# A change to a kernel

A Trainium2 kernel in raw Bass. Each change is traced through the code before it is run; then its result is given, and at the end why.

## The inputs

From the reference program:

~~~python
D_MODEL = 1024
BATCH = 1
SEQ = 512
DEPTH = 2
DEC_BATCH = 8
DEC_SEQ = 1
PAST_LEN = 1024
PAGE_SIZE = 128
ROPE_THETA = 10000.0
LN_EPS = 1e-5
NEG_INF = -1e30
ALPHA = (2 * DEPTH) ** 0.25
BETA = (8 * DEPTH) ** -0.25
N_EVEN = (DEPTH + 1) // 2
N_ODD = DEPTH // 2
WINDOW = 128
SWA_HEADS = 8
SWA_KV_HEADS = 2
SWA_HEAD_DIM = 64
SWA_GROUP = SWA_HEADS // SWA_KV_HEADS
RET_HEADS = 8
RET_DK = 64
RET_DV = 64
RET_CHUNK = 128
SWA_Q_W = SWA_HEADS * SWA_HEAD_DIM
SWA_KV_W = SWA_KV_HEADS * SWA_HEAD_DIM
RET_QK_W = RET_HEADS * RET_DK
RET_V_W = RET_HEADS * RET_DV
EVEN_SPLITS = (SWA_Q_W, SWA_KV_W, SWA_KV_W, RET_QK_W, RET_QK_W, RET_V_W, RET_V_W)
EVEN_IN_W = SWA_Q_W + 2 * SWA_KV_W + 2 * RET_QK_W + 2 * RET_V_W
EVEN_OUT_W = SWA_Q_W + RET_V_W
MLA_HEADS = 8
MLA_Q_RANK = 256
MLA_KV_RANK = 128
MLA_NOPE = 64
MLA_ROPE = 32
MLA_V = 64
MLA_IN_W = MLA_Q_RANK + MLA_KV_RANK + MLA_ROPE
MLA_ROW_W = MLA_KV_RANK + MLA_ROPE
Q_BLOCK = 128
N_MEM = 256
MEM_HEADS = 4
MOE_TOP_K = 2
~~~

The reference program's inputs, by name, type and shape:

~~~text
x_prompt: float32 [1, 512, 1024]
x_sample: float32 [8, 1, 1024]
mem_prompt: float32 [1, 256, 1024]
cache_swa_k: float32 [1, 8, 128, 2, 64]
cache_swa_v: float32 [1, 8, 128, 2, 64]
state_ret: float32 [1, 8, 8, 64, 64]
cache_mla: float32 [1, 80, 128, 160]
page_table: int32 [8, 8]
cache_mem_k: float32 [2, 8, 256, 4, 64]
cache_mem_v: float32 [2, 8, 256, 4, 64]
w_in_even: float32 [1, 1024, 2816]
swa_sink: float32 [1, 8]
ret_gn_g: float32 [1, 512]
ret_gn_b: float32 [1, 512]
w_out_even: float32 [1, 1024, 1024]
w_in_odd: float32 [1, 1024, 416]
mla_q_norm: float32 [1, 256]
mla_kv_norm: float32 [1, 128]
w_uq: float32 [1, 256, 768]
w_uk: float32 [1, 128, 8, 64]
w_uv: float32 [1, 128, 8, 64]
w_out_odd: float32 [1, 512, 1024]
w_mem_q: float32 [2, 1024, 256]
w_mem_k: float32 [2, 1024, 256]
w_mem_v: float32 [2, 1024, 256]
w_mem_o: float32 [2, 256, 1024]
moe_w_group: float32 [2, 1024, 4]
moe_b_group: float32 [2, 4]
moe_w_router: float32 [2, 1024, 16]
moe_b_router: float32 [2, 16]
moe_w_in: float32 [2, 16, 1024, 512]
moe_w_out: float32 [2, 16, 256, 1024]
ln_g: float32 [2, 3, 1024]
ln_b: float32 [2, 3, 1024]
~~~

## The kernel

This version passes the check below. Parts that the changes do not touch are left out, as marked.

~~~python
from contextlib import ExitStack
import numpy as np
import concourse.bass as bass
from concourse import mybir
F32 = mybir.dt.float32
I32 = mybir.dt.int32
U32 = mybir.dt.uint32
ALU = mybir.AluOpType
ACT = mybir.ActivationFunctionType
AX = mybir.AxisListType
P = 128
D = 1024
KD = D // P
SEQ = 512
DB = 8
T = SEQ + DB
HALF = T // 2
NT = 5
ROWS = [128, 128, 128, 128, 8]
PAST = 1024
DEPTH = 2
ALPHA = (2 * DEPTH) ** 0.25
# ... lines 23 to 28 left out
SLOTS = 5
ARENA = 21300
PIECE = 2048
EXTRA_SLOTS = 4
# ... lines 33 to 38 stand in the diff
def tile_cols(t):
    return slice(t * P, t * P + ROWS[t])
def shape_constants():
    f = np.float32
# ... lines 43 to 81 left out
    small[:, LIMITS:LIMITS + STEPS] = CAP * np.arange(1, STEPS + 1)
# ... lines 83 to 87 left out
    before = np.arange(NE)[None, :] < np.arange(NE)[:, None]
    route[:, 2:4] = before.reshape(1, 2, P)
    return {
        "c_ident": np.eye(P, dtype=f),
# ... lines 92 to 177 left out
def decoder_step(nc, io, outs):
# ... lines 179 to 183 left out
    W = []
# ... lines 185 to 221 left out
    for n, (name, src, shape, last) in enumerate(W):
        slots = range(SLOTS + EXTRA_SLOTS if name[0] in ("wi", "wo") else SLOTS)
        slot = min(slots, key=lambda q: J[W[held[q][-1]][3]] if q in held else -1)
        before = held.setdefault(slot, [])
# ... lines 226 to 229 left out
    with ExitStack() as ctx:
        def sb(name, shape, dt=F32):
            return ctx.enter_context(nc.sbuf_tensor(name, shape, dt))
        def sem(name):
            return ctx.enter_context(nc.semaphore(name))
        PS = ctx.enter_context(nc.psum_tensor("PS", [P, 4, 1024], F32))
        ring = sb("ring", [P, SLOTS, PIECE])
        x = sb("x", [P, NT, D])
        xT = sb("xT", [P, KD, T])
        oT = xT
        ident = sb("ident", [P, P])
# ... lines 241 to 247 left out
        lnc = sb("lnc", [P, 3 * DEPTH, 2, KD])
# ... lines 249 to 270 left out
        rms = sb("rms", [P, 2, 4])
# ... lines 272 to 297 left out
        S = part(4, 64)
# ... lines 299 to 325 left out
        xsT = part(2, KD, CAP)
        ex = part(2, 2, CAP)
        actT = part(2, 2, CAP)
# ... lines 329 to 347 left out
        hot_place = part(2 * NT, CAP)
# ... lines 349 to 367 left out
        kvg = part(P)
        qg = part(2)
# ... lines 370 to 374 left out
        krp = part(16, P, at0=qn_at)
        srow = [part(1032, at0=0), part(1032, at0=qr_at - 512)]
        pTn = part(2, P, at0=1032)
        ctx_row = part(2, P, at0=1288)
# ... lines 379 to 395 stand in the diff
        spill_s = [{n: sem(f"spill{l}_{n}") for n in ("weights_in", "xs_in", "pe", "act", "dve", "y_out")} for l in range(DEPTH)]
        n_stored = [0]
        def pair(key):
            return PS[:, J[key] % 4, :]
        def full(eng, key):
            n = J[key]
            eng.wait_ge(pair_full[n % 4], n // 4 + 1)
        def free(ins, key):
            ins.then_inc(pair_free[J[key] % 4], 1)
# ... lines 405 to 410 stand in the diff
            size = int(np.prod(shape))
            at_ = ARENA - (SLOTS + EXTRA_SLOTS - slot) * PIECE
            v = ring[:, slot, 0:size] if slot < SLOTS else arena[:, at_:at_ + size]
# ... lines 414 to 437 left out
        SCALE = {"swa": 0.125, "mem0": 0.125, "mem1": 0.125, "mla": 96.0 ** -0.5}
        block = ctx.enter_context(nc.Block())
        @block.sync
# ... lines 441 to 450 stand in the diff
                name, src, shape, last = W[n]
                slot, use, before = PLACE[n]
                if before is not None:
                    full(sp, W[before][3])
                if slot >= SLOTS:
                    sp.wait_ge(s["x_ready"], NT * 3 * name[1] + 1)
                sp.dma_start(wview(name), src).then_inc(slot_landed[slot], 16)
            def spilled_weights(l, n):
                sem_ = spill_s[l]
                with spilled(sp, l):
                    for slot in range(3):
                        full(sp, W[max(m for m in range(n) if PLACE[m][0] == slot)][3])
                    for j in range(SPILL):
                        if j:
                            sp.wait_ge(sem_["pe"], 3 * j)
                        e = sp.value_load(spill[0:1, 1 + j:2 + j], min_val=0, max_val=NE - 1)
                        sp.dma_start(ring[:, 0:2, :].rearrange("p a (k n) -> p (a k) n", n=512),
                                     io["moe_w_in"][l, bass.ds(e, 1)].rearrange("o (k p) n -> p (o k) n", p=P)
                                     ).then_inc(sem_["weights_in"], 16)
                        sp.dma_start(ring[:, 2, :].rearrange("p (k n) -> p k n", k=2),
                                     io["moe_w_out"][l, bass.ds(e, 1)].rearrange("o (k p) n -> p (o k) n", p=P)
                                     ).then_inc(sem_["weights_in"], 16)
                    sp.wait_ge(sem_["pe"], 3 * SPILL)
            pages_before = WI[("out", 1, 0)]
            for n in range(len(W)):
                if W[n][0] == ("uk",):
                    spilled_weights(0, n)
                if n == pages_before:
                    sp.wait_ge(s["ptab_in"], 16)
                    sp.wait_ge(s["moe_done"], 1)
                    for b in range(DB):
                        for pg in range(NPAGE):
                            i = b * NPAGE + pg
                            r = sp.value_load(ptab[0:1, i:i + 1], min_val=0, max_val=79)
                            page = io["cache_mla"][0, bass.ds(r, 1)].rearrange("o p r -> p (o r)")
                            sp.dma_start(nat[:, i, :], page[:, 0:P]).then_inc(s["pages_in"], 16)
                            sp.dma_start(natr[:, 32 * i:32 * i + 32], page[:, P:ROW_W]).then_inc(s["pages_in"], 16)
# ... lines 488 to 490 left out
        def _(pool):
            step = [0]
            def load(dst, src, signal):
                pool.dma_start(dst, src).then_inc(s[signal], 16)
            def store(dst, src):
                pool.dma_start(dst, src).then_inc(s["stored"], 16)
                n_stored[0] += 1
            def load_ln(i):
                load(lnb[:, 0, :], io["ln_g"][i // 3, i % 3].partition_broadcast(P), "ln_in")
                load(lnb[:, 1, :], io["ln_b"][i // 3, i % 3].partition_broadcast(P), "ln_in")
            n_rstd = [0]
            def power(v):
                n_rstd[0] += 1
                pool.wait_ge(s["var_ready"], n_rstd[0])
                pool.tensor_tensor(v, v, small[0:v.shape[0], 36:36 + v.shape[1]], ALU.pow).then_inc(s["rstd_ready"], 1)
# ... lines 506 to 508 left out
            def gains(i, t):
                if t == 0:
                    pool.wait_ge(s["ln_in"], 32 * (i + 1))
                    if i % 3 == 1:
                        pool.wait_ge(s["x_out"], 16 * NT * (i // 3 + 1))
# ... lines 514 to 519 left out
            def dispatch(l):
                for t in range(NT):
                    pool.wait_ge(s["ln_norm"], NT * (3 * l + 1) + t + 1)
                    pool.dma_start(x_rows[t * P:t * P + ROWS[t], :], x[0:ROWS[t], t, :]).then_inc(s["x_out"], 16)
                pool.wait_ge(s["x_out"], 16 * NT * (l + 1))
# ... lines 525 to 566 left out
            load(lnc[:, :, :, :], io["ln_by_feature"], "lnc_in")
            pool.dma_start(y_rows.rearrange("(s b) d -> s b d", b=NB)[:, NE:, :], io["c_no_row"].to_broadcast([CAP, SPILL, D])
                           ).then_inc(s["no_rows"], 16)
            load(ptab[:, :], io["page_table"].rearrange("(o b) g -> o (b g)", o=1), "ptab_in")
            for l in range(DEPTH):
# ... lines 572 to 577 left out
            load(gng[:, 0, :], io["ret_gn_g"][0].partition_broadcast(P), "gn_in")
            load(gng[:, 1, :], io["ret_gn_b"][0].partition_broadcast(P), "gn_in")
            full(pool, ("mkT", 1))
            for dst, name in ((Kw, "cache_swa_k"), (Vw, "cache_swa_v")):
                load(dst[0:127, :, :], io[name][0, :, 1:128].rearrange("b s h d -> s b (h d)"), "cache_in")
            taken(pool, ("va",))
            taken(pool, ("kaTok",))
            for b in range(DB):
                load(Kw[127:128, b, :], sRs[b:b + 1, :], "newk_in")
                load(Vw[127:128, b, :], v_tok[b:b + 1, 4, 0:128], "newk_in")
            store(swa_k_p[0, 0].rearrange("s h d -> s (h d)"), ka_tok[:, :])
            store(swa_v_p[0, 0].rearrange("s h d -> s (h d)"), v_tok[:, 3, 0:128])
            pool.wait_ge(s["cache_in"], 32)
            pool.wait_ge(s["newk_in"], 16 * 16)
            for src, dst in ((Kw, swa_k_s), (Vw, swa_v_s)):
                store(dst[0].rearrange("b s h d -> s b (h d)"), src[:, :, :])
            full(pool, ("swO",))
            for par in range(2):
                for b in range(DB):
                    load(Ss[par * 64:par * 64 + 64, b, :, :],
                         io["state_ret"][0, b].rearrange("(j t) k e -> t k j e", t=2)[par], "state_in")
            pool.wait_ge(s["rope_done"], 14)
            pool.wait_ge(s["const_in"], 16 * 7)
            for n in range(1, 4):
                if n > 1:
                    full(pool, ("retO", n - 1))
                pool.tensor_tensor(qd, qrT[:, :, tile_cols(n)], qdec[:, :, :], ALU.mult).then_inc(s["qd_ready"], 1)
                power(st[:, 16:24])
            power(st[:, 16:24])
            pool.wait_ge(s["qd_ready"], 3)
            load(route[:, :, :], io["c_route"], "route_in")
# ... lines 609 to 615 left out
            power(rstd[0:ROWS[0], 0, 0:1])
            power(rstd[0:ROWS[1], 1, 0:1])
            power(st[0:8, 16:24])
            for t in range(2, NT):
                power(rstd[0:ROWS[t], t % 2, 0:1])
            pool.wait_ge(s["gated_ready"], 5)
            full(pool, ("y", 0, 4))
# ... lines 623 to 633 stand in the diff
                    full(pool, ("pkT", 1))
                    load_ln(3)
                    pool.wait_ge(s["stored"], 16 * n_stored[0])
                    powers(3 * l)
                else:
                    pool.wait_ge(s["states_out"], 16 * 2 * (DB + 1))
                for b in range(DB):
                    for dst, name, sg in ((Kc, "cache_mem_k", "kc_in"), (Vc, "cache_mem_v", "vc_in")):
                        load(dst[:, b, :, :], io[name][l, b].rearrange("(c p) h d -> p c (h d)", p=P), sg)
                for t in range(NT):
                    gains(3 * l, t)
                pool.wait_ge(s["x_ready"], NT * (3 * l + 1))
                load_ln(3 * l + 1)
                powers(3 * l + 1)
# ... lines 648 to 655 stand in the diff
                r = ROWS[t]
                pool.wait_ge(s["ln_norm"], NT * 5 + t + 1)
                pool.tensor_tensor(x[0:r, t, :], x[0:r, t, :], lnb[0:r, 1, :], ALU.add).then_inc(s["x_ready"], 1)
                pool.wait_ge(s["x_ready"], NT * 5 + t + 1)
                dst = y_prompt[0, t * P:t * P + P] if t < 4 else y_sample.rearrange("b s d -> (b s) d")
                store(dst, x[0:ROWS[t], t, :])
            pool.wait_ge(s["stored"], 16 * n_stored[0])
        @block.tensor
        def _(pe):
# ... lines 665 to 670 left out
                mm.then_inc(pair_full[J[key] % 4], 1)
            def transpose_x(i, more=None):
                for t in range(NT):
# ... lines 674 to 682 stand in the diff
            def by_feature(key, lhs, rhs, nk, out_rows=slice(0, P), start=True, last=True):
                o = pair(key)
                for k in range(nk):
# ... lines 686 to 689 left out
            def attention(kind, score, apply, between=lambda n: None):
# ... lines 691 to 696 left out
                def step_t(i):
# ... lines 698 to 702 left out
                    for c in range(w // P):
                        for h in range(g):
                            col = (c * g + h) * P
                            mm = pe.transpose(o[:, col:col + P], b[:, h, c * P:c * P + P], ident[:, :])
# ... lines 707 to 721 left out
            pe.wait_ge(s["ident_in"], 16)
            transpose_x(-1)
            mem_tok = arena[:, 2048:4096].rearrange("p (a b) -> p a b", a=2)
            pe.wait_ge(s["mem_loaded"], 16)
            for m in range(2):
                key = ("memT", m)
                o = open_(key)
                for k in range(KD):
                    mm = pe.transpose(o[:, k * P:k * P + P], mem_tok[:, m, k * P:k * P + P], ident[:, :])
                close(mm, key)
            taken(pe, ("memT", 1))
            for l in range(DEPTH):
# ... lines 734 to 768 left out
            def chunks(what, i, j):
# ... lines 770 to 812 left out
            pe.wait_ge(s["cache_in"], 32)
# ... lines 814 to 965 left out
            def cross_attention(l):
# ... lines 967 to 990 left out
                pe.wait_ge(s["q_wide_ready"], l + 1)
                scores = pair(("msS", l))
                for key in (("kcT", l, 0), ("kcT", l, 1), ("msS", l), ("kcT", l, 2), ("kcT", l, 3), None):
                    if key is not None and key[0] == "kcT":
                        g = key[2]
                        o = open_(key)
                        for bb in range(2):
                            for hc in range(2):
                                for c in range(2):
                                    col = bb * 512 + hc * 256 + c * P
# ... lines 1001 to 1024 left out
                for bank in range(2):
                    for c in range(2):
                        col = (2 * bank + c) * P
                        mm = pe.transpose(o[:, col:col + P], sRm[:, bank, c * P:c * P + P], ident[:, :])
# ... lines 1029 to 1043 left out
            def router_logits(l):
                key = ("rt", l)
                def tile(t):
                    taken(pe, ("xT", 3 * l + 1, t))
                    for k in range(KD):
                        mm = pe.matmul(pair(key)[0:ROWS[t], t * 32:t * 32 + 20], xT[:, k, tile_cols(t)], wr[:, l, k, :],
                                       start=(k == 0), stop=(k == KD - 1))
                    return mm
                def after(t):
                    if t == 0:
                        return
                    if t == 1:
                        open_(key)
                        pe.wait_ge(s["router_in"], 16 * 8)
# ... lines 1058 to 1062 left out
            def experts(l):
# ... lines 1064 to 1073 left out
                pe.wait_ge(s["places_ready"], l + 1)
                for n in range(2 * NT):
                    r = ROWS[n % NT]
                    mm = pe.matmul(o[0:CAP, 0:NB], hot_place[0:r, n, :], hot_block[0:r, n, :], start=(n == 0), stop=(n == 2 * NT - 1))
# ... lines 1078 to 1085 stand in the diff
                        col = 512 * (c // 2) + CAP * (c % 2)
                        for k in range(KD):
                            mm = pe.matmul(o[:, col:col + CAP], w(k)[:, c * P:c * P + P], xT_[:, k, :], start=(k == 0), stop=(k == KD - 1))
                    return mm
                def output(o, w, a):
                    for h in range(2):
                        for c in range(2):
                            mm = pe.matmul(o[0:CAP, 512 * h:512 * h + 512], a[:, c, :], w[:, c, 512 * h:512 * h + 512],
# ... lines 1094 to 1133 left out
            def latent_attention():
                taken(pe, ("xT", 2, 4))
# ... lines 1136 to 1138 left out
                for c in range(4):
                    mm = pe.transpose(o[:, c * P:c * P + P], wview(("uk",))[:, c * P:c * P + P], ident[:, :])
                close(mm, key)
                def oin_back(t):
# ... lines 1143 to 1145 left out
                    pe.wait_ge(s["oin_ready"], t + 1)
# ... lines 1147 to 1176 left out
                def q_rope_back(t):
                    key = ("qrT", t)
                    o = open_(key)
                    pe.wait_ge(s["qrtok_ready"], t + 1)
# ... lines 1181 to 1240 left out
                def page_scores(b):
# ... lines 1242 to 1246 left out
                    for h in range(2):
                        pe.matmul(o[:, 512 * h:512 * h + 512], qlS[:, b, :], ckvp[:, b % 2, 512 * h:512 * h + 512],
                                  start=True, stop=False, skip_group_check=True, **wide(r0))
                        for pg in range(4):
                            col = 512 * h + pg * P
# ... lines 1252 to 1278 left out
                def outputs_back():
# ... lines 1280 to 1282 left out
                    for i in range(2):
                        mm = pe.transpose(o[:, i * P:i * P + P], ctx_row[:, i, :], ident[:, :])
# ... lines 1285 to 1291 left out
                for j in range(4):
                    key = ("uv", j)
                    open_(key)
                    for q in range(2):
                        h = 2 * j + q
                        mm = by_feature(key, lambda k: wview(("uv",))[:, 64 * h:64 * h + 64], lambda k: ctxT[:, h, :], 1,
                                        out_rows=slice(64 * q, 64 * q + 64))
# ... lines 1299 to 1311 left out
        CHUNKS = [(("qa", j), qaT[:, j, :]) for j in range(4)] + [(("ka", j), kaD[:, j, :]) for j in range(2)]
# ... lines 1313 to 1328 left out
        @block.scalar
        def _(act):
            def copy(dst, src):
                return act.activation(dst, src, ACT.Copy)
# ... lines 1333 to 1340 stand in the diff
                for t in range(NT):
                    r = ROWS[t]
# ... lines 1343 to 1351 stand in the diff
            for l in range(DEPTH):
                if l:
                    act.wait_ge(s["mk_stored"], 1)
                for m in range(2):
# ... lines 1356 to 1358 left out
                    free(copy(mv[:, l, m, :], pair(key)[:, 512:768]), key)
                take(("mkT", l), mkT[:, l, :, :], lambda o: o[:, 0:512].rearrange("p (c q) -> p c q", c=2))
            def swap(i):
# ... lines 1362 to 1365 left out
                for q in range(4):
                    a, b = 32 * q, 32 * (q ^ 1)
                    ins = copy(halves(swapb[a:a + 32, i % 2, :]), halves(pair(key)[b:b + 32, :]))
                ins.then_inc(s["swapped"], 1)
# ... lines 1370 to 1374 left out
            free(copy(v_tok[0:8, 4, 0:P], pair(key)[0:8, 512:640]), key)
            def take_projected(key):
# ... lines 1377 to 1380 left out
                elif key[0] == "vr":
                    i = key[1]
                    if key[2] == 0:
                        take(key, v_tok[:, 0:4, P + 256 * i:P + 256 * i + 256], lambda o: o.rearrange("p (t n) -> p t n", t=4))
                    else:
                        take(key, v_tok[0:8, 4, P + 256 * i:P + 256 * i + 256], lambda o: o[0:8, 0:256])
# ... lines 1387 to 1396 left out
            free(copy(sRs[0:8, :], pair(key)[0:8, P:2 * P]), key)
            take_projected(("qr", 0))
            def attention(kind, between=lambda n: None):
                base = A0[kind]
                blocks = BLOCKS[kind]
                def exps(i):
# ... lines 1403 to 1407 left out
                    for h in range(g):
                        ins = act.activation(prob_view(kind, i)[:, h, :], score_view(kind, i)[:, h, :], ACT.Exp,
# ... lines 1410 to 1443 left out
            for key in SWA_SAMPLE:
                if key[0] in ("vr", "g"):
                    take_projected(key)
                elif key == ("kwT",):
                    take(key, pbuf[:, 0, :], lambda o: o)
                elif key == ("swS",):
                    take(key, sTs.rearrange("p (b k h) -> p k b h", b=8, k=2),
                         lambda o: o.rearrange("p (k n) -> p k n", k=2)[:, :, 0:32].rearrange("p k (b h) -> p k b h", b=8))
                elif key == ("swT",):
                    row_exps(sRs, 64, P, 0.125, True)
                    take(key, pTs_sw, lambda o: o[:, 0:64])
                elif key == ("swO",):
                    take(key, o_swa_s, lambda o: o[:, 0:32].rearrange("p (c b) -> p c b", c=4))
            def take_gated(n):
                r = ROWS[n]
                take(("retG", n), oT[:, 4:8, tile_cols(n)], lambda o: o[:, 0:4 * r].rearrange("p (c q) -> p c q", c=4))
# ... lines 1460 to 1462 left out
            free(act.activation(ks_tok[0:8, :], pair(("skT",))[0:8, 0:512], ACT.Copy, scale=0.125), ("skT",))
            take_gated(3)
            take(("sO",), soT, lambda o: o[:, 0:32].rearrange("p (c b) -> p c b", c=4))
            taken(act, ("sU", 3))
            for par in range(2):
                for b in range(DB):
                    act.dma_start(ret_s[0, b].rearrange("(j t) k e -> t k j e", t=2)[par],
                                  Ss[par * 64:par * 64 + 64, b, :, :]).then_inc(s["states_out"], 16)
                act.dma_start(ret_p[0, 0].rearrange("(j t) k e -> t k j e", t=2)[par], S[par * 64:par * 64 + 64, :, :]
                              ).then_inc(s["states_out"], 16)
            take_gated(4)
            def cross_attention(l):
                for j in range(2):
                    take(("mq", l, j), halves(qmT[:, j, :]), halves)
                act.wait_ge(s["states_out"], 16 * 2 * (DB + 1))
                attention(f"mem{l}")
                act.wait_ge(s["q_wide_zero"], l + 1)
                for h in range(4):
                    q = 64 * (h % 2)
                    ins = copy(q_wide[q:q + 64, h // 2, :, h], qmT[q:q + 64, h // 2, 512:520])
                ins.then_inc(s["q_wide_ready"], 1)
                for g in range(4):
                    take(("kcT", l, g), KcT[:, g % 2, :, :, :], lambda o: o.rearrange("p (a b c) -> p a b c", a=2, b=2))
# ... lines 1486 to 1488 left out
                for i in range(2):
                    ins = act.activation(sRm[:, i, :], pair(key)[:, 512 * i:512 * i + 256], ACT.Exp, bias=st[:, 26 + i:27 + i],
                                         scale=0.125, accum_out=st[:, 28 + i:29 + i])
                free(ins, key)
                take(("msT", l), pTm, lambda o: o[:, 0:512].rearrange("p (i c r) -> p i c r", i=2, c=2))
                take(("msO", l), oT[:, 0:2, 512:520], lambda o: o[:, 0:16].rearrange("p (c b) -> p c b", c=2))
            def experts(l):
                for n in range(2):
                    act.wait_ge(s["router_neg"], 2 * l + n + 1)
# ... lines 1498 to 1504 stand in the diff
                    if e >= 2:
                        full(act, ("moeH", l, e - 2))
                    free(gained(lambda k: xsT[:, e % 2, k, :], features(pair(key)), 3 * l + 1), key)
                def step_h(e):
# ... lines 1509 to 1512 left out
                    act.activation(ex[:, e % 2, :, :], pair(key)[:, 0:2 * CAP].rearrange("p (c q) -> p c q", c=2), ACT.Exp, scale=-1.0
                                   ).then_inc(s["moe_exp"], 1)
                def step_y(e):
# ... lines 1516 to 1518 left out
                    take(key, ybuf[0:CAP, e % 2, :], lambda o: o[0:CAP, :])
                    taken(act, key)
                    act.dma_start(y_rows.rearrange("(s b) d -> s b d", b=NB)[:, e, :], ybuf[0:CAP, e % 2, :]).then_inc(y_out[e % 2], 16)
# ... lines 1522 to 1525 left out
                with spilled(act, l):
                    act.wait_ge(y_out[0], 16 * uses(NE, 2, l, NE - 2))
                    for j in range(SPILL):
                        act.wait_ge(sem_["pe"], 3 * j + 1)
                        gained(lambda k: xsT[:, 0, k, :], features(PS[:, 0, :]), 3 * l + 1).then_inc(sem_["act"], 1)
                        act.wait_ge(sem_["pe"], 3 * j + 2)
                        act.activation(ex[:, 0, :, :], PS[:, 1, 0:2 * CAP].rearrange("p (c q) -> p c q", c=2), ACT.Exp, scale=-1.0
# ... lines 1533 to 1536 left out
                        copy(ybuf[0:CAP, 0, :], PS[0:CAP, 2, :]).then_inc(sem_["act"], 1)
                        act.wait_ge(sem_["act"], 3 * j + 3)
                        act.dma_start(y_rows.rearrange("(s b) d -> s b d", b=NB)[:, NE + j, :], ybuf[0:CAP, 0, :]
                                      ).then_inc(sem_["y_out"], 16)
                for t in range(NT):
                    r = ROWS[t]
                    act.wait_ge(y_in[t], 32 * (l + 1))
                    v = y_of[0:r, 0, t, :]
                    act.activation(v, v, ACT.Copy, scale=rs[0:r, 8, t:t + 1]).then_inc(s["y_scaled"], 1)
            def latent_attention():
                take(("ukT",), ukT, lambda o: o[:, 0:512].rearrange("p (c q) -> p c q", c=4))
                act.wait_ge(s["odd_in"], 32)
                def back(t):
# ... lines 1550 to 1552 left out
                    r = ROWS[t]
                    for c in range(2):
                        act.activation(cqT[:, c, tile_cols(t)], o[:, c * P:c * P + r], ACT.Copy, scale=qg[:, c:c + 1])
                    copy(ckvT[:, tile_cols(t)], o[:, 2 * P:2 * P + r])
                    free(copy(krT4[:, tile_cols(t)], o[:, 3 * P:3 * P + r]), key)
                for t in range(NT):
# ... lines 1559 to 1561 left out
                    if t:
                        act.wait_ge(s["sq_done"], t)
                    act.activation(scratch[0:r, 0:256], pair(key)[0:r, 0:256], ACT.Square, accum_out=rms[0:r, t % 2, 0:1])
                    act.activation(scratch[0:r, 256:384], pair(key)[0:r, 256:384], ACT.Square,
                                   accum_out=rms[0:r, t % 2, 1:2]).then_inc(s["sq_done"], 1)
# ... lines 1567 to 1577 left out
                act.wait_ge(s["qrS_zero"], 1)
                copy(qlS[:, :, 0:8], q_lat[:, :, 512:520].rearrange("p h b -> p b h"))
                full(act, ("qrT", 4))
                for q in range(4):
                    ins = copy(qrS[32 * q:32 * q + 32, q, :, 0:8], pair(("qrT", 4))[32 * q:32 * q + 32, 0:64].rearrange("p (h b) -> p b h", h=8))
# ... lines 1583 to 1606 left out
                for i in range(2):
                    ins = copy(ctxT[:, :, 512 + 4 * i:516 + 4 * i].rearrange("p h b -> p b h"),
# ... lines 1609 to 1612 left out
            act.wait_ge(s["lnc_in"], 16)
# ... lines 1614 to 1624 left out
        def _(dve):
            steps = [0]
            def link(ins):
                ins.then_inc(s["vec_step"], 1)
                steps[0] += 1
                dve.wait_ge(s["vec_step"], steps[0])
            dve.wait_ge(s["const_in"], 16 * 7)
            def rotate_chunk(i):
                key, dst = CHUNKS[i]
# ... lines 1634 to 1638 left out
                dve.tensor_tensor(dst, dst, swapb[:, i % 2, :], ALU.add).then_inc(s["rope_done"], 1)
# ... lines 1640 to 1651 left out
            def attention(kind, between=lambda n: None):
# ... lines 1653 to 1674 left out
                def scale(i):
# ... lines 1676 to 1682 left out
                    for h in range(g):
                        v = prob_view(kind, i)[:, h, :]
                        ins = dve.tensor_scalar(v, v, rowsum[:, m, h:h + 1], None, ALU.mult)
                    ins.then_inc(s["probs_ready"], 1)
# ... lines 1687 to 1708 left out
            def memory_rows_softmax(l):
# ... lines 1710 to 1715 left out
                for i in range(2):
                    ins = dve.tensor_scalar(sRm[:, i, :], sRm[:, i, :], st[:, 30 + i:31 + i], None, ALU.mult)
                ins.then_inc(s["row_probs"], 1)
            dve.wait_ge(s["sink_in"], 32)
# ... lines 1720 to 1725 left out
            def variance(ins):
                ins.then_inc(s["var_ready"], 1)
# ... lines 1728 to 1736 left out
            def new_state(n):
# ... lines 1738 to 1747 left out
                free(dve.tensor_tensor(S[64:P, :, :], u[64:P, :, 64:P], S[64:P, :, :], ALU.add), key)
            def gated(n):
                key = ("retO", n) if n < 4 else ("sOt",)
                r = ROWS[n]
# ... lines 1752 to 1767 left out
                free(dve.tensor_tensor(by_bank, o, mean_b.unsqueeze(3).to_broadcast([r, 2, 4, 64]), ALU.subtract), key)
# ... lines 1769 to 1776 left out
            dve.wait_ge(s["gn_in"], 32)
# ... lines 1778 to 1786 left out
            def new_sample_state(j):
# ... lines 1788 to 1790 left out
                for q in (0, 64):
                    ins = dve.scalar_tensor_tensor(Ss[q:q + 64, :, j, :], Ss[q:q + 64, :, j, :], small[q:q + 64, 12 + j:13 + j],
                                                   u[q:q + 64, :, q:q + 64], ALU.mult, ALU.add)
                free(ins, key)
            def norm(i):
                def stats(t):
                    r = ROWS[t]
                    xt = x[0:r, t, :]
# ... lines 1799 to 1805 stand in the diff
                        free(dve.scalar_tensor_tensor(xt, xt, ALPHA, pair(key)[0:r, :], ALU.mult, ALU.add), key)
                        taken(dve, key)
                    else:
                        n = NT * (i // 3) + t + 1
                        dve.wait_ge(s["y_scaled"], n)
                        y1, y2 = (y_of[0:r, c, t, :] for c in range(2))
                        link(dve.scalar_tensor_tensor(y1, y2, rs[0:r, 9, t:t + 1], y1, ALU.mult, ALU.add))
                        dve.scalar_tensor_tensor(xt, xt, ALPHA, y1, ALU.mult, ALU.add).then_inc(s["combined"], 1)
                        dve.wait_ge(s["combined"], n)
# ... lines 1815 to 1818 left out
                def normalise(t, n):
                    r = ROWS[t]
                    xt = x[0:r, t, :]
                    dve.wait_ge(s["rstd_ready"], n)
                    ins = dve.tensor_scalar(xt, xt, mv_t[0:r, t % 2, 0:1], rstd[0:r, t % 2, 0:1], ALU.subtract, ALU.mult)
                    if i == 3 * DEPTH - 1:
                        link(ins)
# ... lines 1826 to 1831 stand in the diff
                n = stats(0)
                if i == 0:
                    for j in range(2, 4):
                        new_sample_state(j)
                for t in range(NT):
                    more = stats(t + 1) if t + 1 < NT else None
                    normalise(t, n)
# ... lines 1839 to 1844 stand in the diff
                link(dve.tensor_tensor(tmp, v, mb, ALU.is_equal))
                link(dve.tensor_tensor(tmp, tmp, io4, ALU.mult))
                link(dve.tensor_reduce(rs[:, 11, :], tmp, AX.X, ALU.min))
                link(dve.tensor_tensor(out, rs[:, 11, :].unsqueeze(2).to_broadcast([P, NT, 4]), io4, ALU.is_equal))
            def router(l):
# ... lines 1850 to 1854 left out
                free(dve.tensor_tensor(L[0:8, 4, :], o[0:8, 4, 0:20], rb[0:8, l, :], ALU.add), key)
# ... lines 1856 to 1893 left out
                free(dve.tensor_copy(so_far[:, 0, :], ranks[:, 0, :]), key)
# ... lines 1895 to 1941 left out
            def experts(l):
# ... lines 1943 to 1956 left out
                def link_spilled(ins):
                    ins.then_inc(sem_["dve"], 1)
# ... lines 1959 to 1967 left out
            def latent_attention():
                dve.wait_ge(s["odd_in"], 32)
                dve.memset(qlS, 0.0)
                dve.memset(qrS, 0.0).then_inc(s["qrS_zero"], 1)
                for t in range(NT):
# ... lines 1973 to 1979 left out
                    dve.wait_ge(s["sq_done"], t + 1)
# ... lines 1981 to 1989 left out
                    dve.tensor_copy(kr4[0:r, t % 2, :].rearrange("p (a b) -> p a b", a=4),
                                    kr.unsqueeze(1).to_broadcast([r, 4, 32])).then_inc(s["oin_ready"], 1)
                def rotate(t):
# ... lines 1993 to 1995 left out
                    if t:
                        dve.wait_ge(s["qrtok_ready"], t)
# ... lines 1998 to 2003 left out
                    free(dve.tensor_tensor(u[:, :, 16:32], o[:, :, 0:16], tab[:, :, 48:64].to_broadcast([r, 8, 16]), ALU.mult), key)
                    taken(dve, key)
                    if t < 4:
                        dve.tensor_tensor(q, q, u, ALU.add).then_inc(s["qrtok_ready"], 1)
                    else:
                        link(dve.tensor_tensor(q, q, u, ALU.add))
                        dve.tensor_copy(qr_rep[0:8, :, :].rearrange("p h (a e) -> p h a e", a=4),
                                        q.unsqueeze(2).to_broadcast([8, 8, 4, 32])).then_inc(s["qrtok_ready"], 1)
                def take(key, dst, src):
                    full(dve, key)
                    free(dve.tensor_copy(dst, src), key)
                for j in (0, 2):
                    take(("qn", j), halves(qnT[:, j, :]), halves(pair(("qn", j))))
                rotate(0)
                for h in (0, 2, 4, 6):
                    take(("ql", h), halves(q_lat[:, h, :]), halves(pair(("ql", h))))
# ... lines 2020 to 2024 left out
                for i in range(2):
                    own = small[:, OWN + 8 * i:OWN + 8 * i + 8]
                    ins = dve.tensor_tensor(srow[i][:, 1024:1032], pair(key)[:, 512 * i:512 * i + 8], own, ALU.add)
                free(ins, key)
# ... lines 2029 to 2041 left out
                def page_latents(b):
                    if b % 2 == 0:
                        take(("pcT", b), ckvp[:, b % 2, :], pair(("pcT", b)))
                for b in (0, 2, 4):
                    page_latents(b)
                page_maxima(0)
                page_scale(0)
                page_latents(6)
                page_maxima(1)
# ... lines 2051 to 2056 stand in the diff
            memory_rows_softmax(0)
            norm(1)
            dve.wait_ge(s["router_in"], 16 * 8)
            experts(0)
# ... lines 2061 to 2069 left out
_INS = ["x_prompt", "x_sample", "mem_prompt", "cache_swa_k", "cache_swa_v", "state_ret", "cache_mla", "page_table",
        "cache_mem_k", "cache_mem_v", "w_in_even", "swa_sink", "ret_gn_g", "ret_gn_b", "w_out_even", "w_in_odd",
        "mla_q_norm", "mla_kv_norm", "w_uq", "w_uk", "w_uv", "w_out_odd", "w_mem_q", "w_mem_k", "w_mem_v", "w_mem_o",
# ... lines 2073 to 2075 left out
def kernel(**inputs):
# ... lines 2077 to 2081 left out
    arrays, io = {}, {}
# ... lines 2083 to 2090 left out
    ln_g, ln_b = (given[n].reshape(3 * DEPTH, 1, KD, P) for n in ("ln_g", "ln_b"))
# ... lines 2092 to 2096 left out
        io[name] = nc.dram_tensor(f"in_{name}_dram", a.shape, _mybir.dt.from_np(a.dtype), kind="ExternalInput").ap()
# ... lines 2098 to 2102 left out
~~~

## The check

Each version is built for the chip and then run in the instruction-level simulator with its race detector on. The run must end, and the outputs must be finite and agree with the reference within bounds. A version can fail by a data race, a semaphore race, a deadlock, NaN or inf, wrong values, a read of memory that it has not written, or a refusal by the build. The simulator fills memory that was never written with NaN and refuses most reads of bytes that still belong to an earlier tile.

## Change 1, to the kernel above

~~~diff
--- before.py
+++ after.py
@@ -33,6 +33,7 @@
 CAP = 96
 SPILL = 2 * T // (CAP + 1)
 NB = NE + SPILL
+SHARE = 4
 STEPS = (T - 1) // CAP
 LIMITS, TOKENS, FILLED, IOTA, OWN = 44, 52, 57, 60, 192
 EIN_W = 2816
@@ -379,17 +380,18 @@
         qr_rep = part(8, P, at0=768)
         pTp = pT[:, :, :].rearrange("p a (g r) -> p a g r", g=NPAGE)
         ckvp = pbuf
-        names = ["x_loaded", "mem_loaded", "const_in", "ident_in", "router_in", "sink_in", "gn_in", "cache_in",
+        names = ["mem_loaded", "const_in", "ident_in", "router_in", "sink_in", "gn_in", "cache_in",
                  "state_in", "newk_in", "kc_in", "vc_in", "odd_in", "ptab_in", "pages_in", "ln_in", "stored",
                  "mk_stored", "var_ready", "rstd_ready", "x_ready", "ln_norm", "swapped", "rope_done", "negmax_ready", "probs_ready",
                  "vec_step", "act_step", "pool_step", "g_exp", "qd_ready", "vm_ready", "gated_ready",
                  "row_neg", "row_exp", "row_probs", "router_neg", "router_exp", "moe_exp",
                  "moe_done", "picks_ready", "places_ready", "route_in", "no_rows", "lnc_in",
-                 "x_out", "q_wide_zero", "q_wide_ready", "states_out", "y_scaled", "combined", "sq_done", "qrS_zero", "oin_ready", "qrtok_ready"]
+                 "x_out", "xT_shared", "q_wide_zero", "q_wide_ready", "states_out", "y_scaled", "combined", "sq_done", "qrS_zero", "oin_ready", "qrtok_ready"]
         s = {n: sem(n) for n in names}
         pair_full = [sem(f"pair_full{i}") for i in range(4)]
         pair_free = [sem(f"pair_free{i}") for i in range(4)]
         slot_landed = [sem(f"slot_landed{i}") for i in range(SLOTS + EXTRA_SLOTS)]
+        x_in = [sem(f"x_in{t}") for t in range(NT)]
         xs_in = [sem(f"xs_in{i}") for i in range(3)]
         y_out = [sem(f"y_out{i}") for i in range(2)]
         y_in = [sem(f"y_in{t}") for t in range(NT)]
@@ -405,6 +407,9 @@
         def taken(eng, key):
             n = J[key]
             eng.wait_ge(pair_free[n % 4], n // 4 + 1)
+        def chunk_cols(k, r):
+            c = 512 * (k // SHARE) + (k % SHARE) * r
+            return slice(c, c + r)
         def wview(name):
             n = WI[name]
             shape, slot = W[n][2], PLACE[n][0]
@@ -441,10 +446,10 @@
         def _(sp):
             def load(dst, src, signal):
                 sp.dma_start(dst, src).then_inc(s[signal], 16)
+            load(ident[:, :], io["c_ident"], "ident_in")
             for t in range(NT):
                 src = io["x_prompt"][0, t * P:t * P + P] if t < 4 else io["x_sample"].rearrange("b s d -> (b s) d")
-                load(x[0:ROWS[t], t, :], src, "x_loaded")
-            load(ident[:, :], io["c_ident"], "ident_in")
+                sp.dma_start(x[0:ROWS[t], t, :], src).then_inc(x_in[t], 16)
             load(arena[:, 2048:4096].rearrange("p (a b) -> p a b", a=2),
                  io["mem_prompt"][0].rearrange("(m p) d -> p m d", p=P), "mem_loaded")
             def load_piece(n):
@@ -623,11 +628,7 @@
             load_ln(0)
             for l in range(DEPTH):
                 if l == 1:
-                    load(kvg[:, :], io["mla_kv_norm"][0].partition_broadcast(P), "odd_in")
-                    pool.dma_start(qg[:, :], io["mla_q_norm"][0].rearrange("(k p) -> p k", p=P),
-                                   allow_slow_non_contiguous=True).then_inc(s["odd_in"], 16)
                     for t in range(NT):
-                        power(rms[0:ROWS[t], t % 2, 2:4])
                         pool.wait_ge(s["oin_ready"], t + 1)
                         dst = mla_p[0, 0, t * P:t * P + P] if t < 4 else mla_s[0].rearrange("b s r -> (b s) r")
                         store(dst, rows[0:ROWS[t], t, :])
@@ -648,8 +649,14 @@
                 dispatch(l)
                 powers(3 * l + 2)
                 if l == 0:
+                    load(kvg[:, :], io["mla_kv_norm"][0].partition_broadcast(P), "odd_in")
+                    pool.dma_start(qg[:, :], io["mla_q_norm"][0].rearrange("(k p) -> p k", p=P),
+                                   allow_slow_non_contiguous=True).then_inc(s["odd_in"], 16)
                     for t in range(NT):
+                        if t:
+                            power(rms[0:ROWS[t - 1], (t - 1) % 2, 2:4])
                         gains(2, t)
+                    power(rms[0:ROWS[NT - 1], (NT - 1) % 2, 2:4])
                     pool.wait_ge(s["x_ready"], NT * 3)
                     pool.nop().then_inc(s["moe_done"], 1)
             for t in range(NT):
@@ -674,9 +681,9 @@
                     key = ("xT", i, t)
                     o = open_(key)
                     r = ROWS[t]
-                    pe.wait_ge(s["x_loaded"], 16 * NT) if i < 0 else pe.wait_ge(s["ln_norm"], NT * i + t + 1)
+                    pe.wait_ge(x_in[t], 16) if i < 0 else pe.wait_ge(s["ln_norm"], NT * i + t + 1)
                     for k in range(KD):
-                        mm = pe.transpose(o[:, k * r:k * r + r], x[0:r, t, k * P:k * P + P], ident[0:r, 0:r])
+                        mm = pe.transpose(o[:, chunk_cols(k, r)], x[0:r, t, k * P:k * P + P], ident[0:r, 0:r])
                     close(mm, key)
                     if more:
                         more(t)
@@ -1078,8 +1085,7 @@
                 close(mm, key)
                 def rows_to_features(o, src):
                     for k in range(KD):
-                        col = 512 * (k // 4) + CAP * (k % 4)
-                        mm = pe.transpose(o[:, col:col + CAP], src[0:CAP, k * P:k * P + P], ident[0:CAP, 0:CAP])
+                        mm = pe.transpose(o[:, chunk_cols(k, CAP)], src[0:CAP, k * P:k * P + P], ident[0:CAP, 0:CAP])
                     return mm
                 def hidden(o, w, xT_):
                     for c in range(4):
@@ -1333,8 +1339,8 @@
             def take(key, dst, src):
                 full(act, key)
                 free(copy(dst, src(pair(key)) if callable(src) else src), key)
-            def gained(dst, src, i):
-                for k in range(KD):
+            def gained(dst, src, i, chunks=range(KD)):
+                for k in chunks:
                     ins = act.activation(dst(k), src(k), ACT.Identity, scale=lnc[:, i, 0, k:k + 1], bias=lnc[:, i, 1, k:k + 1])
                 return ins
             def take_xT(i):
@@ -1343,9 +1349,13 @@
                     if i >= 0:
                         key = ("xT", i, t)
                         full(act, key)
-                        free(gained(lambda k: xT[:, k, tile_cols(t)], lambda k: pair(key)[:, k * r:k * r + r], i), key)
+                        dst, src = lambda k: xT[:, k, tile_cols(t)], lambda k: pair(key)[:, chunk_cols(k, r)]
+                        gained(dst, src, i, range(SHARE - 1))
+                        act.wait_ge(s["xT_shared"], NT * i + t + 1)
+                        free(gained(dst, src, i, range(SHARE - 1, SHARE)), key)
                         continue
-                    take(("xT", i, t), xT[:, :, tile_cols(t)], lambda o: o[:, 0:KD * r].rearrange("p (k q) -> p k q", k=KD))
+                    take(("xT", i, t), xT[:, :, tile_cols(t)].rearrange("p (a k) q -> p a k q", a=2),
+                         lambda o: o.rearrange("p (a n) -> p a n", a=2)[:, :, 0:SHARE * r].rearrange("p a (k q) -> p a k q", k=SHARE))
             take_xT(-1)
             for m in range(2):
                 take(("memT", m), memT[:, :, m * P:m * P + P], lambda o: o.rearrange("p (k q) -> p k q", k=KD))
@@ -1498,7 +1508,7 @@
                     v = (rA, rs[:, 5:6, :])[n]
                     act.activation(v, v, ACT.Exp).then_inc(s["router_exp"], 1)
                 def features(o):
-                    return lambda k: o[:, 512 * (k // 4) + CAP * (k % 4):512 * (k // 4) + CAP * (k % 4) + CAP]
+                    return lambda k: o[:, chunk_cols(k, CAP)]
                 def step_x(e):
                     key = ("moeX", l, e)
                     full(act, key)
@@ -1799,7 +1809,7 @@
                     if i:
                         dve.wait_ge(s["x_ready"], NT * (i - 1) + t + 1)
                     else:
-                        dve.wait_ge(s["x_loaded"], 16 * NT)
+                        dve.wait_ge(x_in[t], 16)
                     if i % 3 < 2:
                         key = ("y", i, t)
                         full(dve, key)
@@ -1826,6 +1836,14 @@
                         dve.wait_ge(s["ln_in"], 32 * (i + 1))
                         ins = dve.tensor_tensor(xt, xt, lnb[0:r, 0, :], ALU.mult)
                     ins.then_inc(s["ln_norm"], 1)
+                def to_xT(t):
+                    key = ("xT", i, t)
+                    r = ROWS[t]
+                    full(dve, key)
+                    for k in range(SHARE, KD):
+                        ins = dve.tensor_scalar(xT[:, k, tile_cols(t)], pair(key)[:, chunk_cols(k, r)], lnc[:, i, 0, k:k + 1],
+                                                lnc[:, i, 1, k:k + 1], ALU.mult, ALU.add)
+                    ins.then_inc(s["xT_shared"], 1)
                 if i == 0:
                     for j in range(2):
                         new_sample_state(j)
@@ -1839,6 +1857,10 @@
                     n = more
                     if i == 0 and t == 0:
                         gated(4)
+                    if i < 3 * DEPTH - 1 and t:
+                        to_xT(t - 1)
+                if i < 3 * DEPTH - 1:
+                    to_xT(NT - 1)
             def first_max(out, m, v, tmp):
                 mb = m.unsqueeze(2).to_broadcast([P, NT, 4])
                 io4 = small[:, 32:36].unsqueeze(1).to_broadcast([P, NT, 4])
@@ -2051,6 +2073,7 @@
                 page_scale(1)
             def wide_queries(l):
                 dve.memset(q_wide, 0.0).then_inc(s["q_wide_zero"], 1)
+            dve.wait_ge(s["lnc_in"], 16)
             norm(0)
             wide_queries(0)
             attention("mem0")
~~~

### Trace

1. Hunks, in order.
- `SHARE = 4`.
- `x_loaded` is dropped; `xT_shared` and `x_in[0..4]` are added.
- `chunk_cols(k, r)` gives PSUM columns inside a pair.
- SP loads `ident` first, then each x tile on `x_in[t]`.
- Pool: the `kvg`/`qg` loads and `power(rms…)` leave `l == 1`; they enter the `l == 0` tail, interleaved with `gains(2, t)`.
- PE `transpose_x` waits on `x_in[t]` and writes to `chunk_cols`; `rows_to_features` does likewise.
- ACT: `gained` takes `chunks`; `take_xT` handles chunks 0..3 and waits on `xT_shared`; the `i = -1` view is reshaped; `features` uses `chunk_cols`.
- DVE: `stats` waits on `x_in[t]`; new `to_xT` writes xT chunks 4..7; its calls sit in `norm`; a wait on `lnc_in` is added.

2. Columns. For r = 128, k = 0..7 gives 0, 128, 256, 384, 512, 640, 768, 896, the old layout. For r = 8 it gives 0, 8, 16, 24, 512, 520, 528, 536. For CAP the formula equals the old `512 * (k // 4) + CAP * (k % 4)`. The `i = -1` source view `[:, :, 0:SHARE * r]` has shape [P, 2, 4, r] and the destination is [P, 2, 4, r]; for r = 8 it reads 0:32 and 512:544, exactly the written columns.

3. Banks. A pair is 1024 fp32, 4096 bytes, so two banks. ACT reads columns below 512, DVE columns from 512. The Trainium skill, "PSUM — Partial Sum Buffer", warns that two readers on one bank collide; these two sit in different banks. The `tensor_scalar` has one PSUM tensor input and two fp32 SBUF pointer scalars, and computes in·gain + bias, as the ACT Identity does.

4. `x_in`. Each semaphore has one DMA, value 16. PE waits `x_in[t] >= 16`, DVE the same in `stats` for i = 0. No printed line still uses `x_loaded`. PE still waits `ident_in >= 16`. Five semaphores are added net.

5. `xT_shared` counts. `to_xT` runs for i = 0..4, five times each, from DVE alone. ACT waits `NT * i + t + 1`: 1 at (0,0), 13 at (2,2), 25 at (4,4), each the increment of that same tile. The pair is freed by ACT's chunk 3, issued after that wait, so `taken` on an xT key covers both engines, and PE cannot overwrite bank 1 early. `lnc` is read by DVE after the new `lnc_in >= 16` wait.

6. Can `to_xT` block DVE? DVE order is stats(0), stats(1), normalise(0), stats(2), normalise(1), to_xT(0), stats(3), normalise(2), to_xT(1), stats(4), normalise(3), to_xT(2), normalise(4), to_xT(3), to_xT(4). to_xT(0) comes before stats(3), and needs PE to close ("xT", i, 0). With four pairs in rotation and order y0..y4, xT0.., y4 reuses y0's pair, xT0 reuses y1's (freed in stats(1)), xT1 y2's, xT2 y3's, xT3 y4's, xT4 xT0's. Each is freed before the matching `to_xT`. The job order J is left out; under this order no cycle forms. For i = 0 the keys ("retG", 4) and the `gated(4)` call precede, and `gated(4)` runs at t = 0, before to_xT(0).

7. DVE writes into `xT`, which is also `oT`. Earlier readers are PE matmuls that precede the transpose in PE order, and `full(dve, key)` follows that transpose's increment. ACT's earlier writes to `oT[:, 4:8, …]` were consumed by the y matmuls, also earlier on PE. The write is ordered through PE.

8. The moved loads. `kvg = part(P)` and `qg = part(2)` are arena parts declared at lines 368-369, in a group after the expert buffers (`xsT`, `hot_place`). Do they overlay expert-phase bytes still in use? The old load stood after `pool.wait_ge(s["x_ready"], NT * 3)`. The new load stands after `powers(2)`, whose last `power` waits `var_ready` for stats(4) of norm(2). That stats follows `y_scaled` for all tiles and DVE's reads of `y_of` closed by `combined`. ACT's `y_scaled` follows its whole expert phase, and the `y_in` gathers follow the `y_out` stores. So expert-phase readers are finished by then. The offsets of `part` are left out. Norm(2)'s remaining work touches `x`, `mv_t`, `rstd`, `lnc`, `xT`; `lnc` is its own tensor. Extra weight slots at the arena's top wait `x_ready >= 4` for layer 1's and are read by PE before the y rows exist. `odd_in` still reaches 32 from two DMAs, awaited only at 32.

9. Power count order. `power` waits `var_ready >= n_rstd`. Old order: powers(2), gains(2,0..4), rms 0..4. New: powers(2), gains(2,0), rms0, gains(2,1), …, rms3, gains(2,4), rms4. The sequence of powers is unchanged, so `rstd_ready` numbers keep their meaning.

10. Can rms0 before gains(2,1) deadlock? rms0 needs DVE's variance for latent tile 0. That needs DVE past all of norm(2), `odd_in` (issued already), ACT's `sq_done`, and PE's projection after `taken(pe, ("xT", 2, 4))`. PE's transposes wait on `ln_norm`, not `x_ready`. In norm(2), stats waits `x_ready >= NT + t + 1`, from gains(1). Weights: the `load_piece` wait on `x_ready` applies only to slots at or above SLOTS; `uk` and the odd projection use slots 0..4. Does SP meet an extra-slot wait first? Layer-1 `wi`/`wo` come after ("out", 1, 0), where SP already waits `moe_done`. No printed wait in the latent front end names `x_ready`.

11. Later trips. gains(2,4) waits behind rms3, and `moe_done` now behind rms4. rms(t) for t ≥ 2 reuses `rms[:, t % 2]`, governed by DVE and ACT, with `back(t-1)` needing `oin_ready`. The pool stores of `rows[:, t]` come later now, but `rows` is indexed per tile. Does any weight needed before rms4 lie behind `moe_done`? SP waits at `pages_before = WI[("out", 1, 0)]`; pieces from there on serve the output projection and what follows it, after the latent front end. The cycle does not close on printed lines.

12. gains overwrites `x[t]` in place while PE transposed it. Lines 514-519 hold that guard and are left out; the move only delays gains(2, 1..4), and its consumers wait `x_ready`. `load_ln(3)` still follows gains(2,4) and the `x_ready >= 15` wait. The removed block carried only the `var_ready` waits, which moved along; the `oin_ready` waits remain. Pool's write of `rms[.., 2:4]` follows DVE's variance increment, as the `power` body shows.

13. Weighing. No printed line yields a certain fault. The remaining risks are an unseen arena overlap under the earlier `kvg`/`qg` load, and an unseen pair order blocking `to_xT`. The riskiest new access is DVE's read of bank 1 of an xT pair, closed by `full(dve, key)` before it and by `act.wait_ge(s["xT_shared"], NT * i + t + 1)` ahead of the free. The version is forecast to pass.

Verdict before the run: it passes the check (chance of passing: 66 in 100).

### Result

The version passed the check.

## Why change 1 passed

A near version failed with a data race:

~~~text
PsumBankConflict: PSUM bank conflict (core 0): Activation READ(PS) and the earlier DVE READ(PS) both use PSUM bank 6, partitions 0-31, and nothing orders them: the earlier instruction is DVE instruction #272 and engine Activation is only synchronized with DVE instructions through #269.
[cut]
~~~

From that version to this one (the hunks that bear on the fault; 2 others are left out):

~~~diff
--- before.py
+++ after.py
@@ -34,5 +34,5 @@
 SPILL = 2 * T // (CAP + 1)
 NB = NE + SPILL
-SHARE = 5
+SHARE = 4
 STEPS = (T - 1) // CAP
 LIMITS, TOKENS, FILLED, IOTA, OWN = 44, 52, 57, 60, 192
@@ -408,4 +408,7 @@
             n = J[key]
             eng.wait_ge(pair_free[n % 4], n // 4 + 1)
+        def chunk_cols(k, r):
+            c = 512 * (k // SHARE) + (k % SHARE) * r
+            return slice(c, c + r)
         def wview(name):
             n = WI[name]
@@ -681,5 +684,5 @@
                     pe.wait_ge(x_in[t], 16) if i < 0 else pe.wait_ge(s["ln_norm"], NT * i + t + 1)
                     for k in range(KD):
-                        mm = pe.transpose(o[:, k * r:k * r + r], x[0:r, t, k * P:k * P + P], ident[0:r, 0:r])
+                        mm = pe.transpose(o[:, chunk_cols(k, r)], x[0:r, t, k * P:k * P + P], ident[0:r, 0:r])
                     close(mm, key)
                     if more:
@@ -1348,10 +1350,11 @@
                         key = ("xT", i, t)
                         full(act, key)
-                        dst, src = lambda k: xT[:, k, tile_cols(t)], lambda k: pair(key)[:, k * r:k * r + r]
+                        dst, src = lambda k: xT[:, k, tile_cols(t)], lambda k: pair(key)[:, chunk_cols(k, r)]
                         gained(dst, src, i, range(SHARE - 1))
                         act.wait_ge(s["xT_shared"], NT * i + t + 1)
                         free(gained(dst, src, i, range(SHARE - 1, SHARE)), key)
                         continue
-                    take(("xT", i, t), xT[:, :, tile_cols(t)], lambda o: o[:, 0:KD * r].rearrange("p (k q) -> p k q", k=KD))
+                    take(("xT", i, t), xT[:, :, tile_cols(t)].rearrange("p (a k) q -> p a k q", a=2),
+                         lambda o: o.rearrange("p (a n) -> p a n", a=2)[:, :, 0:SHARE * r].rearrange("p a (k q) -> p a k q", k=SHARE))
             take_xT(-1)
             for m in range(2):
@@ -1839,5 +1842,5 @@
                     full(dve, key)
                     for k in range(SHARE, KD):
-                        ins = dve.tensor_scalar(xT[:, k, tile_cols(t)], pair(key)[:, k * r:k * r + r], lnc[:, i, 0, k:k + 1],
+                        ins = dve.tensor_scalar(xT[:, k, tile_cols(t)], pair(key)[:, chunk_cols(k, r)], lnc[:, i, 0, k:k + 1],
                                                 lnc[:, i, 1, k:k + 1], ALU.mult, ALU.add)
                     ins.then_inc(s["xT_shared"], 1)
~~~

The weak place is the split read of an `("xT", i, t)` pair. ScalarE runs `gained(dst, src, i, range(SHARE - 1))` and VectorE runs `to_xT` after the same `full`, with no wait between them. The Trainium skill, "PSUM — Partial Sum Buffer", gives the rule: two engines on one bank and quadrant collide, read against read and on disjoint columns too. The message applies the same rule.

`c = 512 * (k // SHARE) + (k % SHARE) * r` with `SHARE = 4` keeps the engines apart. Chunks 0..3 start below column 512, and chunks 4..7 start at 512 or above, for r = 128 and r = 8 alike.

The near version used `k * r:k * r + r` with `SHARE = 5`. At r = 128 that was safe: VectorE read columns 640..1023, and ScalarE's chunk 4 followed the `xT_shared` wait. At r = 8 all eight chunks lay in columns 0..63. ScalarE's unwaited chunks 0..3 (columns 0..31) shared a bank with VectorE's chunks 5..7 (columns 40..63). Bank 6 is the first bank of pair 3, which `to_xT` reaches only at r = 8, so the pair is likely the 8-row tile's. The pass is a simulator result; on the chip it is not run.

The trace in hindsight. Steps 2 and 3 decided it: the r = 8 start columns 0..24 and 512..536 put the two readers in different banks. Step 13 credited the `xT_shared` wait, which orders only chunk 3 and the free.

Step 8 is false in "wait `x_ready >= 4` for layer 1's": `NT * 3 * name[1] + 1` gives 16 for layer 1.

Step 6 assumed the job order J. Step 8 rested on unseen `part` offsets and the `powers` body, step 10 on the unseen order of `W`, step 12 on the left-out rest of the `gains` body. For the simulator, the result settles the doubts on `kvg`/`qg` overlap and on `to_xT` blocking.

To carry over. When the evacuation of one PSUM tile is split between ScalarE and VectorE with no wait between them, compute each engine's columns for every tile size, the short last tile included, and confirm that they fall in different 512-column fp32 banks.
